# A change to a kernel

A Trainium2 kernel in raw Bass. Each change is traced through the code before it is run; then its result is given, and at the end why.

## The inputs

From the reference program:

~~~python
D_MODEL = 1024
BATCH = 1
SEQ = 256
DEPTH = 2
HEAD_DIM = 64
BRANCH_WIDTH = 512
N_BRANCH = 4
SSM_HEADS = 8
SSM_HEAD_DIM = 64
SSM_INNER = SSM_HEADS * SSM_HEAD_DIM
SSM_GROUPS = 2
SSM_STATE = 128
SSM_CONV = 4
SSM_CHUNK = 256
SSM_CONV_CH = SSM_INNER + 2 * SSM_GROUPS * SSM_STATE
FOX_HEADS = 8
MOBA_HEADS = 8
MOBA_BLOCK = 256
MOBA_TOPK = 3
MOBA_Q_BLOCK = 64
DSA_HEADS = 8
IDX_HEADS = 4
IDX_DIM = 64
DSA_TOPK = 256
Q_BLOCK = 128
ROPE_THETA = 10000.0
FFN_HIDDEN = -(-8 * D_MODEL // (3 * 256)) * 256
EPS = 1e-6
IN_SPLITS = (
    SSM_INNER, SSM_INNER, SSM_GROUPS * SSM_STATE, SSM_GROUPS * SSM_STATE, SSM_HEADS,
    FOX_HEADS * HEAD_DIM, FOX_HEADS * HEAD_DIM, FOX_HEADS * HEAD_DIM, FOX_HEADS,
    MOBA_HEADS * HEAD_DIM, MOBA_HEADS * HEAD_DIM, MOBA_HEADS * HEAD_DIM,
    DSA_HEADS * HEAD_DIM, DSA_HEADS * HEAD_DIM, DSA_HEADS * HEAD_DIM,
    IDX_HEADS * IDX_DIM, IDX_DIM, IDX_HEADS,
)
D_IN = sum(IN_SPLITS)
MEM_LEN = 256
NORM_EPS = 1e-6
def setup_inputs(seed=0):
    out = dict(first_inputs(seed))
    for name, value in second_inputs(seed + 1).items():
        if name != "x":
            out[name + "_2"] = value
    return out
def setup_inputs(seed=0):
    import zlib
    import numpy as np
    out = dict(_drawn_inputs(seed))
    spreads = {}
    factors = {'b_gate': 4.061,
     'mla_norm_q_2': 8.0,
     'mla_norm_kv_2': 5.012,
     'sg_ln_g_2': 3.588,
     'sg_ln_b_2': 8.0,
     'gla_b_gate_2': 5.486,
     'gla_norm_2': 2.746,
     'dn_norm_2': 3.48,
     'norm_xattn_2': 8.0,
     'norm_mem_2': 5.727}
    for name, (base, spread) in spreads.items():
        noise = np.random.default_rng([zlib.crc32(name.encode()), seed]).standard_normal(out[name].shape)
        drawn = base * np.exp(spread * noise) if base else spread * noise
        out[name] = jnp.asarray(drawn.astype(out[name].dtype))
    for name, factor in factors.items():
        out[name] = (out[name] * factor).astype(out[name].dtype)
    return out
~~~

## The kernel

This version passes the check below. Parts that the changes do not touch are left out, as marked.

~~~python
from contextlib import ExitStack
import numpy as np
import concourse.bass as bass
from concourse import mybir
F32 = mybir.dt.float32
F32R = mybir.dt.float32r
BF16 = mybir.dt.bfloat16
I32 = mybir.dt.int32
U32 = mybir.dt.uint32
ALU = mybir.AluOpType
ACT = mybir.ActivationFunctionType
AX_X = mybir.AxisListType.X
P = 128
SEQ = 256
NT = SEQ // P
# ... lines 16 to 25 left out
C_ID, C_U, C_MT, C_MQ, N_CONST = 0, 128, 640, 768, 896
# ... lines 27 to 54 left out
        same = r[:, None] // (2 * b) == r[None, :] // (2 * b)
# ... lines 56 to 64 left out
def column(ap, n):
    return ap.broadcast_to([ap.shape[0], n])
# ... lines 67 to 128 left out
def first_block(nc, ps, x, con, bfc, a):
    with ExitStack() as ctx:
        place = [29056]
        def at(name, shape, dt=F32, offset=None):
            size = int(np.prod(shape[1:])) * (2 if dt == BF16 else 4)
            if offset is None:
                offset = place[0]
                place[0] = (offset + size + 31) // 32 * 32
            return nc.alloc_sbuf_tensor_at("a_" + name, shape, dt, offset=offset)
# ... lines 138 to 142 left out
        ident = con[:, C_ID:C_ID + P]
        ident_bf, maskT_bf, maskQ_bf = (bfc[:, i, :] for i in range(3))
        tri = con[:, C_U:C_U + NT * SEQ].rearrange("p (t l) -> p t l", t=NT)
# ... lines 146 to 158 left out
        xd = at("xd", [P, 2, NT, W1], offset=base + 16512)
        y = at("y", [P, NT, W1], offset=base + 24704)
        base = place[0]
        ys = at("ys", [P, 4, 4, SEQ])
        rl = at("rl", [P, 4, 384], offset=base + 8192)
        hhi, hlo = (at(n, [P, SPLITS, 2 * SEQ], F32R, offset=base + i * 6144) for i, n in enumerate(("hhi", "hlo")))
        base = place[0]
        fq, fk, fv = at("fq", [P, 4, SEQ]), at("fk", [P, 4, SEQ]), at("fv", [P, NT, W1])
        dq, dk, dv = fq, fk, fv
        merged = at("merged", [P, KD, SEQ], offset=base)
        base = place[0]
        mq, mk, mv = at("mq", [P, 4, SEQ]), at("mk", [P, 4, SEQ]), at("mv", [P, NT, W1])
        sc8 = at("sc8", [P, 8, 384], offset=base + 4096)
        ahi, alo = (at(n, [P, 4, SEQ], F32R, offset=base + i * 4096) for i, n in enumerate(("ahi", "alo")))
        gpost2 = at("gpost2", [P, D], offset=base + 8192)
        probs = at("probs", [P, 8, SEQ])
        xm = probs[:, :, :].rearrange("p (t a) b -> p t (a b)", t=NT)
        base = place[0]
        pT = at("pT", [P, 8, SEQ])
        iqf = at("iqf", [P, 4, SEQ], offset=base)
        cb = at("cb", [P, 2, 384], offset=base + 4096)
        bhi, blo = (at(n, [P, 4, SEQ], F32R, offset=base + i * 4096) for i, n in enumerate(("bhi", "blo")))
        base = place[0]
        z = at("z", [P, NT, W1])
        gpost1 = at("gpost1", [P, D], offset=base)
        ffg = at("ffg", [P, 2, 2 * SEQ], offset=base)
        o = z
# ... lines 186 to 197 stand in the diff
        top8 = at("top8", [P, 8])
        nmx, rsum, rinv = at("nmx", [P, 2, 8]), at("rsum", [P, 2, 8]), at("rinv", [P, 8])
        ssq, msq, rstd = (at(n, [P, 5, 4]) for n in ("ssq", "msq", "rstd"))
        nhalf = at("nhalf", [P, 4])
        assert place[0] <= 229344, place[0]
        dst = dict(xbc=xbcp[:, :, 3:SEQ + 3], iqk=iqf, few=iqf[:, 2:4, :],
                   fq=fq, fk=fk, fv=fv, mq=mq, mk=mk, mv=mv, dq=dq, dk=dk, dv=dv, z=z)
        isct = [isc[:, 0:P], isc[:, P:3 * P]]
        pent = [pen[:, 0:P], pen[:, P:3 * P]]
        rlt = [rl[:, :, 0:P], rl[:, :, P:3 * P]]
        con1_in = sem("con1_in")
        par_in, small_in, gpost_in = sem("par_in"), sem("small_in"), sem("gpost_in")
        landed = [sem(f"landed{i}") for i in range(SLOTS)]
        hi_ok, lo_ok = sem("hi_ok"), sem("lo_ok")
        full, turn_ps, free_a, free_v = (sem(n) for n in ("full", "turn_ps", "free_a", "free_v"))
        par_ps, par_ok = sem("par_ps"), sem("par_ok")
        ssq_ok, msq_ok, rstd_ok = sem("ssq_ok"), sem("msq_ok"), sem("rstd_ok")
        xn_ok, x_ok, tr_ps, nhi_ok, nlo_ok = (sem(n) for n in ("xn_ok", "x_ok", "tr_ps", "nhi_ok", "nlo_ok"))
        conv_ok, silu_ok, init_ok = sem("conv_ok"), sem("silu_ok"), sem("init_ok")
        few_ps, spv, spe, rope_ok = (sem(n) for n in ("few_ps", "spv", "spe", "rope_ok"))
        lcat_ok, cum_ps, cum_ok = sem("lcat_ok"), sem("cum_ps"), sem("cum_ok")
        cb_ps, cb_ok, xs_ps, xs_ok = sem("cb_ps"), sem("cb_ok"), sem("xs_ps"), sem("xs_ok")
        dec_ps, dec_ok, sc_ok = sem("dec_ps"), sem("dec_ok"), sem("sc_ok")
        y_ps, y_free, yt_ok, yt_ps, yt_out = sem("y_ps"), sem("y_free"), sem("yt_ok"), sem("yt_ps"), sem("yt_out")
        ix_ps, ix_rl, isc_ok, pen_ok = sem("ix_ps"), sem("ix_rl"), sem("isc_ok"), sem("pen_ok")
        qk_ps, mx_ok, ex_ok, pt_ps = sem("qk_ps"), sem("mx_ok"), sem("ex_ok"), sem("pt_ps")
# ... lines 224 to 272 left out
        L = ps[:, 4:8, :].rearrange("p b (s w) -> p (b s) w", s=2)
# ... lines 274 to 283 left out
        with nc.Fori(0, DEPTH) as l:
            with nc.Block() as block:
                @block.sync
                def _(sp_):
# ... lines 288 to 295 left out
                    for h, (k, c, source) in enumerate(parts):
# ... lines 297 to 304 left out
                        if h == SLOTS - 1:
                            for i, name in enumerate(("dt_bias", "a_log", "d_skip", "fox_fbias")):
                                sp_.dma_start(small[:, i, :], a[name][bass.ds(l, 1)].broadcast_to([P, 8])
                                              ).then_inc(small_in, 16)
                        if h == H_BR:
                            sp_.wait_ge(ot_ps, 6)
                            sp_.dma_start(gpost1[:, :], a["norm_mix_post"][bass.ds(l, 1)].broadcast_to([P, D])
                                          ).then_inc(gpost_in, 16)
                            sp_.dma_start(gpost2[:, :], a["norm_ffn_post"][bass.ds(l, 1)].broadcast_to([P, D])
                                          ).then_inc(gpost_in, 16)
                @block.tensor
                def _(pe):
# ... lines 317 to 325 left out
                    def turned(e):
                        for t in range(NT):
                            pe.wait_ge(xn_ok, 2 * e + t + 1)
                            for k in range(KD):
                                c = (k % 2) * SEQ + t * P
                                mm = T.transpose(ps[:, 4 * e + k // 2, c:c + P], xm[:, t, k * P:(k + 1) * P], ident)
# ... lines 332 to 354 left out
                                    if t:
                                        mid(i)
                                    for k in range(KD):
                                        for j, (w, x_) in enumerate(triple(i)):
                                            mm = T.matmul(b[:, t * size:(t + 1) * size], x_[:, k, t * P:(t + 1) * P],
                                                          w[:, k, c:c + size], start=k == 0 and j == 0,
                                                          stop=k == KD - 1 and j == 2)
                                        between(i, t, k)
                            mm.then_inc(full, 1)
                    def turn(name, at_, n):
                        src = H_FEW if (name, at_) == ("iqk", 2) else \
                            [j for j in range(N_IN1) if any(p[3:] == (name, at_) for p in IN1[j][2])][0]
                        b = bank(("turn", name, at_))
                        pe.wait_ge(*freed[unit["in", src, 0]])
                        T.matmul(b[:, 0:n * SEQ], rot, dst[name][:, at_:at_ + n, :], start=True, stop=True
                                 ).then_inc(turn_ps, 1)
                    def gate(g):
                        pe.wait_ge(lo_ok, H_GATE + g + 1)
                        b = bank(("gate", g))
                        block_of(b[:, 0:SEQ], H_GATE + g, 0, False, 0)
                        mid(H_GATE + g)
                        block_of(b[:, SEQ:2 * SEQ], H_GATE + g, P, False, 1).then_inc(full, 1)
                    def few_turn():
                        pe.wait_ge(*freed[unit["in", H_FEW, 0]])
                        for t in range(NT):
                            mm = T.transpose(ps[:, 2, t * P:(t + 1) * P], iqf[:, 3, t * P:(t + 1) * P], ident)
                        mm.then_inc(few_ps, 1)
# ... lines 382 to 392 stand in the diff
                        pe.wait_ge(silu_ok, 1)
                        for g in range(2):
                            T.matmul(ps[:, 2 + g, 0:SEQ], xbc[:, 4 + g, 0:P], xbc[:, 6 + g, :], start=True, stop=True)
                            mm = T.matmul(ps[:, 2 + g, SEQ:384], xbc[:, 4 + g, P:SEQ], xbc[:, 6 + g, P:SEQ],
                                          start=True, stop=True)
                        mm.then_inc(cb_ps, 1)
                        for t in range(NT):
                            for b in range(4):
                                mm = T.transpose(ps[:, 4 + t, b * P:(b + 1) * P], xbc[:, b, t * P:(t + 1) * P], ident)
                        mm.then_inc(xs_ps, 1)
                    def decay(r, j):
                        if r == 0:
# ... lines 405 to 415 stand in the diff
                        pe.wait_ge(rope_ok, 2)
                        base = 64 * (h % 2)
                        T.matmul(ps[:, 4 + 2 * (h % 2), (h // 2) * P:(h // 2 + 1) * P],
                                 iqf[base:base + 64, h // 2, 0:P], iqf[base:base + 64, 2, 0:P], start=True, stop=True)
                        T.matmul(ps[:, 5 + 2 * (h % 2), (h // 2) * SEQ:(h // 2 + 1) * SEQ],
                                 iqf[base:base + 64, h // 2, P:SEQ], iqf[base:base + 64, 2, :],
                                 start=True, stop=True).then_inc(ix_ps, 1)
                    def scan_out():
                        pe.wait_ge(cb_ok, 1)
                        pe.wait_ge(sc_ok, 2)
                        for t in range(NT):
                            for h in range(8):
                                for s in range(t + 1):
                                    c = (t * P) if s == 0 else SEQ
                                    mm = T.matmul(ps[:, 2 + t, h * 64:(h + 1) * 64], sc8[:, h, c:c + P],
                                                  xd[:, 0, s, h * 64:(h + 1) * 64], start=s == 0, stop=s == t)
                        mm.then_inc(y_ps, 1)
                    def y_turn(t):
                        pe.wait_ge(yt_ok, 1)
                        if t:
                            pe.wait_ge(yt_out, t)
                        for b in range(4):
                            mm = T.transpose(ps[:, 3, b * P:(b + 1) * P], y[:, t, b * P:(b + 1) * P], ident)
                        mm.then_inc(yt_ps, 1)
                    def qk(n, s):
                        q, k, _, _ = ATT[n // 2]
                        qt = n % 2
                        w = P * (qt + 1)
                        if s == 0:
                            if n == 0:
                                pe.wait_ge(ix_rl, 1)
                                pe.wait_ge(*freed[unit["in", 13, 0]])
                            else:
                                pe.wait_ge(pt_a, n)
                                pe.wait_ge(pt_v, n)
                            if n == 2:
                                pe.wait_ge(rope_ok, 6)
                            if n == 4:
                                pe.wait_ge(rope_ok, 10)
                            if n >= 4:
                                pe.wait_ge(pen_ok, n - 3)
                        h = head(s)
                        base, blk = 64 * (h % 2), h // 2
# ... lines 459 to 468 stand in the diff
                        if s % 4 == 3:
                            mm.then_inc(qk_ps, 1)
                    def p_turn(n):
                        pe.wait_ge(ex_ok, 2 * n + 2)
                        for s in range(8):
                            for kt in range(n % 2 + 1):
                                mm = T.transpose(L[:, s, kt * P:(kt + 1) * P], probs[:, s, kt * P:(kt + 1) * P], ident)
                        mm.then_inc(pt_ps, 1)
                    def pv(n):
                        pe.wait_ge(pt_a, n + 1)
                        pe.wait_ge(pt_v, n + 1)
                        if n == 0:
                            pe.wait_ge(y_free, 1)
                        else:
                            pe.wait_ge(o_ok, n)
                        if n == 2:
                            pe.wait_ge(*freed[unit["in", 19, 0]])
                        if n == 4:
                            pe.wait_ge(*freed[unit["in", 25, 0]])
                        v = ATT[n // 2][2]
                        for s in range(8):
                            h = head(s)
                            for kt in range(n % 2 + 1):
                                mm = T.matmul(ps[:, 2, h * 64:(h + 1) * 64], pT[:, s, kt * P:(kt + 1) * P],
                                              v[:, kt, h * 64:(h + 1) * 64], start=kt == 0, stop=kt == n % 2)
                        mm.then_inc(o_ps, 1)
                    def o_turn(n):
# ... lines 496 to 500 left out
                        for b in range(4):
                            mm = T.transpose(ps[:, 3, b * P:(b + 1) * P], o[:, n % 2, b * P:(b + 1) * P], ident)
                        mm.then_inc(ot_ps, 1)
                    pe.wait_ge(par_in, 96)
                    T.transpose(ps[:, 4, 0:NPAR1], par[:, :], ident[0:NPAR1, 0:NPAR1]).then_inc(par_ps, 1)
# ... lines 506 to 610 left out
                def _(act):
# ... lines 612 to 666 left out
                    def exps(n, half):
# ... lines 668 to 675 left out
                        for s in range(4 * half, 4 * half + 4):
                            ins = S.activation(probs[:, s, 0:w], L[:, s, 0:w], ACT.Exp,
                                               bias=nmx[:, n % 2, s:s + 1], accum_out=rsum[:, n % 2, s:s + 1])
                        ins.then_inc(ex_ok, 1)
                    def p_out(n):
# ... lines 681 to 686 left out
                        S.copy(pT[:, 0:4, 0:w], L[:, 0:4, 0:w]).then_inc(pt_a, 1)
# ... lines 688 to 708 left out
                    for i in range(H_BR):
# ... lines 710 to 727 left out
                        if i == 8:
# ... lines 729 to 731 left out
                            S.activation(asg[:, 0:8], small[:, 1, :], ACT.Exp).then_inc(spe, 1)
# ... lines 733 to 806 left out
                def _(dve):
                    V = nc.vector
                    n_chain = [0]
                    def link(ins):
                        n_chain[0] += 1
                        ins.then_inc(dch, 1)
                        dve.wait_ge(dch, n_chain[0])
                    def lo(h):
                        dve.wait_ge(hi_ok, h + 1)
                        V.tensor_tensor(part(wlo, h), part(ring, h), part(whi, h).bitcast(F32), ALU.subtract
# ... lines 817 to 836 left out
                    def turned(e, gain):
                        for k in range(KD):
                            dve.wait_ge(nhi_ok, KD * e + k // 2 * 2 + 2)
                            ins = V.scalar_tensor_tensor(
                                nlo[:, k, :], ps[:, 4 * e + k // 2, (k % 2) * SEQ:(k % 2 + 1) * SEQ],
                                parT[:, gain + k:gain + k + 1], nhi[:, k, :].bitcast(F32), ALU.mult, ALU.subtract)
# ... lines 843 to 855 left out
                            else:
                                link(ins)
                    spt = sp[:, 5, :].rearrange("p (t c) -> p t c", t=NT)
                    def softplus_1():
                        dve.wait_ge(few_ps, 1)
                        dve.wait_ge(small_in, 64)
                        few = ps[:, 2, 0:SEQ].rearrange("p (t c) -> p t c", t=NT)
                        V.tensor_scalar(iw[:, :, :], few[:, :, C_IW:C_IW + 4], 0.5, None, ALU.mult)
                        v3 = sp[:, 0, :].rearrange("p (t c) -> p t c", t=NT)
                        V.tensor_tensor(v3[:, :, 0:8], few[:, :, C_DT:C_DT + 8],
                                        small[:, 0:1, :].broadcast_to([P, NT, 8]), ALU.add)
                        link(V.tensor_tensor(v3[:, :, 8:16], few[:, :, C_FF:C_FF + 8],
                                             small[:, 3:4, :].broadcast_to([P, NT, 8]), ALU.add))
                        link(V.tensor_scalar(v3[:, :, 8:16], v3[:, :, 8:16], -1.0, None, ALU.mult))
                        V.scalar_tensor_tensor(sp[:, 1, :], sp[:, 0, :], -1.0, sp[:, 0, :], ALU.mult, ALU.max
                                               ).then_inc(spv, 1)
                    def softplus_2():
                        dve.wait_ge(spe, 1)
                        ins = V.tensor_scalar(sp[:, 3, :], sp[:, 2, :], 1.0, None, ALU.add)
                        ins.then_inc(spv, 1)
                    def softplus_3():
                        dve.wait_ge(spv, 2)
                        dve.wait_ge(spe, 3)
                        link(V.tensor_scalar(sp[:, 1, :], sp[:, 3, :], -1.0, None, ALU.add))
                        link(V.tensor_tensor(sp[:, 1, :], sp[:, 2, :], sp[:, 1, :], ALU.subtract))
                        link(V.reciprocal(sp[:, 5, :], sp[:, 3, :]))
                        link(V.tensor_tensor(sp[:, 1, :], sp[:, 1, :], sp[:, 5, :], ALU.mult))
# ... lines 883 to 890 stand in the diff
                        r = turns.index(("turn", name, at_))
                        dve.wait_ge(turn_ps, r + 1)
                        if r:
                            dve.wait_ge(rope_ok, r)
                        V.tensor_tensor(rt[:, 0:n, :], ps[:, u % 2, 0:n * SEQ].rearrange("p (a b) -> p a b", a=n),
                                        sin.unsqueeze(1).broadcast_to([P, n, SEQ]), ALU.mult).then_inc(free_v, 1)
                        link(V.tensor_tensor(t, t, cos.unsqueeze(1).broadcast_to([P, n, SEQ]), ALU.mult))
# ... lines 898 to 904 stand in the diff
                        dve.wait_ge(xs_ps, 1)
                        xs = ps[:, 4:6, :].rearrange("p t (h c) -> p t h c", h=8)
                        xdt = xd[:, 0, :, :].rearrange("p t (h c) -> p t h c", h=8)
                        xsk = xd[:, 1, :, :].rearrange("p t (h c) -> p t h c", h=8)
                        for t in range(NT):
                            V.tensor_tensor(xdt[:, t], xs[:, t],
                                            spt[:, t, 0:8].unsqueeze(2).broadcast_to([P, 8, 64]), ALU.mult)
                            ins = V.tensor_tensor(xsk[:, t], xs[:, t],
                                                  small[:, 2, :].unsqueeze(2).broadcast_to([P, 8, 64]), ALU.mult)
                        ins.then_inc(xs_ok, 1)
                    def scores(r):
                        dve.wait_ge(cb_ok, 1)
                        dve.wait_ge(dec_ok, 4 * r + 4)
                        V.tensor_tensor(sc8[:, 4 * r:4 * r + 4, :], sc8[:, 4 * r:4 * r + 4, :],
                                        cb[:, r:r + 1, :].broadcast_to([P, 4, 384]), ALU.mult).then_inc(sc_ok, 1)
                    def y_sum():
                        dve.wait_ge(y_ps, 1)
                        dve.wait_ge(xs_ok, 1)
                        V.tensor_tensor(y[:, :, :], ps[:, 2:4, :], xd[:, 1, :, :], ALU.add).then_inc(y_free, 1)
                    def y_gated():
                        dve.wait_ge(y_free, 1)
                        dve.wait_ge(silu_ok, 2)
                        link(V.tensor_tensor(y[:, :, :], y[:, :, :], z[:, :, :], ALU.mult))
                        link(V.tensor_tensor(xd[:, 1, :, :], y[:, :, :], y[:, :, :], ALU.mult))
                        link(V.tensor_reduce(ssq[:, 1, :], xd[:, 1, :, :].rearrange("p t (g c) -> p (t g) c", g=2),
                                             AX_X, ALU.add))
                        mean_square(1, 0, 4, 256)
                    def y_normed():
                        dve.wait_ge(rstd_ok, 3)
                        y4 = y[:, :, :].rearrange("p t (g c) -> p (t g) c", g=2)
                        V.tensor_tensor(y4, y4, rstd[:, 1, :].unsqueeze(2).broadcast_to([P, 4, 256]), ALU.mult
                                        ).then_inc(yt_ok, 1)
                    def maxima(n, half):
# ... lines 938 to 942 left out
                        V.tensor_reduce(nmx[:, n % 2, a:b], L[:, a:b, 0:w], AX_X, ALU.max, negate=True
                                        ).then_inc(mx_ok, 1)
                    def p_out(n):
# ... lines 946 to 949 left out
                        V.tensor_copy(pT[:, 4:8, 0:w], L[:, 4:8, 0:w]).then_inc(pt_v, 1)
                    def o_norm(n):
# ... lines 952 to 956 left out
                        V.tensor_tensor(o[:, n % 2, :].rearrange("p (b a c) -> p b a c", a=2, c=64),
                                        ps[:, 2, :].rearrange("p (b a c) -> p b a c", a=2, c=64),
                                        rinv[:, :].rearrange("p (a b) -> p b a", a=2).unsqueeze(3)
                                        .broadcast_to([P, 4, 2, 64]), ALU.mult).then_inc(o_ok, 1)
# ... lines 961 to 979 left out
                        V.tensor_scalar(pent[t], isct[t], -2e38, NEG, ALU.is_gt, ALU.mult).then_inc(pen_ok, 1)
                    def branch_lo(n):
                        dve.wait_ge(yh_ok, n + 1)
                        hi_, lo_ = ybuf[n % 2]
                        V.tensor_tensor(lo_[:, :, :], ys[:, n, :, :], hi_[:, :, :].bitcast(F32), ALU.subtract
                                        ).then_inc(yl_ok, 1)
                    def gated(i):
                        n, m = i // 4, i % 4
                        if m == 0 and n < 2:
                            dve.wait_ge(sig_ok, n + 1)
                        elif m == 0:
                            dve.wait_ge(*freed[unit["gate", 4 * n + 3]])
                        dve.wait_ge(pr_ps, i + 1)
                        src = ps[:, 4 + i % 4, :].rearrange("p (b c) -> p b c", b=2)
                        gt = gates[:, 8 * n + 2 * m:8 * n + 2 * m + 2, :]
                        out = merged[:, 2 * m:2 * m + 2, :]
                        if n == 0:
                            V.tensor_tensor(out, src, gt, ALU.mult).then_inc(pr_free, 1)
                            return
                        if i > 4:
                            dve.wait_ge(mg_ok, i - 4)
                        V.tensor_tensor(rt[:, :, :], src, gt, ALU.mult).then_inc(pr_free, 1)
                        dve.wait_ge(pr_free, i + 1)
                        V.tensor_tensor(out, out, rt[:, :, :], ALU.add).then_inc(mg_ok, 1)
                    def merged_lo(m):
                        dve.wait_ge(mh_ok, m + 1)
# ... lines 1006 to 1012 stand in the diff
                    dve.wait_ge(par_ps, 1)
                    V.tensor_copy(parT[:, :], ps[:, 4, 0:NPAR1]).then_inc(par_ok, 1)
                    lo(0)
                    dve.wait_ge(par_ok, 1)
                    turned(0, PGM)
                    for i in range(H_BR):
                        for n in range(6):
                            if i == Q_STEP[n] + 1:
                                maxima(n, 1)
                            if i == Q_STEP[n] + 2:
                                p_out(n)
                            if i == Q_STEP[n] + 3:
                                o_norm(n)
                        lo(i + 1)
                        if 1 <= i <= 4:
                            convolve(2 * i - 2)
                            convolve(2 * i - 1)
                        if i == 6:
                            softplus_1()
                        if i == 9:
                            softplus_2()
                            softplus_3()
                        if i == 11:
                            cumulated()
                        if i == 12:
                            state_inputs()
# ... lines 1039 to 1093 left out
                    for i in range(H_FIN + 1, H_END):
# ... lines 1095 to 1105 left out
                        if 0 <= q < KH1 // 2:
                            dve.wait_ge(hh_ok, q + 1)
                            V.tensor_tensor(hidden_of(hlo, q), hid[:, 2 * q:2 * q + 2, :],
                                            hidden_of(hhi, q).bitcast(F32), ALU.subtract).then_inc(hs_ok, 1)
# ... lines 1110 to 1144 left out
def second_block(nc, ps, x, con, bfc, a):
    with ExitStack() as ctx:
# ... lines 1147 to 1158 left out
        ident = con[:, C_ID:C_ID + P]
        ident_bf, maskT_bf, maskQ_bf = (bfc[:, i, :] for i in range(3))
        tri = con[:, C_U:C_U + NT * SEQ].rearrange("p (t l) -> p t l", t=NT)
        upper = con[:, C_U:C_U + P]
        ones = column(con[:, C_U + P - 1:C_U + P], P)
# ... lines 1164 to 1183 left out
        lcat = sb("lcat", [P, NT, 132])
# ... lines 1185 to 1320 left out
        L = ps[:, 4:8, :].rearrange("p b (s w) -> p (b s) w", s=2)
        def system(t, h):
            return (h % 2) * 4 + t * 2 + h // 2
        with nc.Block() as block:
            @block.sync
            def _(sp_):
                sp_.dma_start(con2[:, :], a["constants_2"]).then_inc(con_in, 16)
                sp_.dma_start(pos[64:96, :], a["positions_2"].broadcast_to([32, SEQ])).then_inc(con_in, 16)
# ... lines 1329 to 1332 left out
                def link(ins):
                    n_chain[0] += 1
                    ins.then_inc(dch, 1)
                    dve.wait_ge(dch, n_chain[0])
# ... lines 1337 to 1360 left out
        with nc.Fori(0, DEPTH) as l:
            with nc.Block() as block:
                @block.sync
                def _(sp_):
# ... lines 1365 to 1378 left out
                    for w, (k, c, sources) in enumerate(chunks):
# ... lines 1380 to 1384 left out
                        if w == 0:
                            for i, name in enumerate(("dn_dt_bias_2", "dn_a_log_2")):
                                sp_.dma_start(small[:, i, :], a[name][bass.ds(l, 1)].broadcast_to([P, 4])
                                              ).then_inc(small_in, 16)
                            for i, name in enumerate(("gla_norm_2", "dn_norm_2")):
                                sp_.dma_start(hgain[:, i, :], a[name][bass.ds(l, 1)].broadcast_to([P, 64])
                                              ).then_inc(small_in, 16)
                            for i, name in enumerate(("sg_ln_g_2", "sg_ln_b_2")):
                                sp_.dma_start(lnp[:, i, :], a[name][bass.ds(l, 1)].broadcast_to([P, W2])
# ... lines 1394 to 1405 left out
                def _(pe):
# ... lines 1407 to 1413 left out
                    def transposed(u0, n):
                        pe.wait_ge(xn_ok, n)
                        for k in range(KD):
# ... lines 1417 to 1420 left out
                            for t in range(NT):
                                mm = T.transpose(b[:, (k % 2) * SEQ + t * P:(k % 2) * SEQ + (t + 1) * P],
                                                 xm[:, t, k * P:(k + 1) * P], ident)
# ... lines 1424 to 1462 left out
                    def b_turn(n):
                        pe.wait_ge(bt_in, n + 1)
                        for b in range(2):
                            for t in range(NT):
                                mm = T.transpose(ps[:, 3, b * SEQ + t * P:b * SEQ + (t + 1) * P],
                                                 ob[:, t, b * P:(b + 1) * P], ident)
                        mm.then_inc(bt_ps, 1)
                    pe.wait_ge(par_in, 144)
                    T.transpose(ps[:, 2, 0:NPAR2], par[:, :], ident[0:NPAR2, 0:NPAR2]).then_inc(par_ps, 1)
                    for g in range(4):
                        mm = T.transpose(ps[:, 3, g * P:(g + 1) * P], sgw[:, g, :], ident)
# ... lines 1474 to 1480 left out
                    for t in range(NT):
                        for b in range(2):
                            T.transpose(ps[:, 2, b * SEQ + t * P:b * SEQ + (t + 1) * P], cq[:, t, b * P:(b + 1) * P],
                                        ident)
                        mm = T.transpose(ps[:, 3, t * P:(t + 1) * P], ckv[:, t, :], ident)
# ... lines 1486 to 1507 left out
                    for s in range(8):
                        t, h = s // 4, s % 4
                        w = P * (t + 1)
                        T.matmul(L[:, s, 0:w], qT[:, h, t * P:(t + 1) * P], kT[:, h, 0:w], start=True, stop=False)
                        mm = T.matmul(L[:, s, w - P:w], ident_bf, maskQ_bf, start=False, stop=True)
# ... lines 1513 to 1515 left out
                    for s in range(8):
                        for k in range(s // 4 + 1):
                            mm = T.transpose(L[:, s, k * P:(k + 1) * P], probs[:, s, k * P:(k + 1) * P], ident)
# ... lines 1519 to 1552 left out
                    for t in range(NT):
                        T.matmul(ps[:, 3, 0:SEQ], lcat[:, t, 0:P], tri[:, t, :], start=t == 0, stop=t == NT - 1)
                    for t in range(NT):
                        T.matmul(ps[:, 2, 4 * t:4 * t + 4], upper, lcat[:, t, P:P + 4], start=True, stop=True)
                    T.matmul(ps[:, 2, 8:12], ones, lcat[:, 0, P:P + 4], start=True, stop=True).then_inc(cum_ps, 1)
# ... lines 1558 to 1590 left out
                    for t in range(NT):
                        for h in range(4):
                            s = system(t, h)
                            out = ps[:, 4 + s // 4, (s % 4) * P:(s % 4 + 1) * P]
                            T.matmul(out, column(lcat[:, t, P + h:P + h + 1], P), upper, start=True, stop=False)
                            T.matmul(out, ident_bf, maskT_bf, start=False, stop=True)
                            mm = T.matmul(ps[:, 6 + s // 4, (s % 4) * P:(s % 4 + 1) * P], column(beta[:, t, h:h + 1], P),
                                          ident, start=True, stop=True)
# ... lines 1599 to 1603 left out
                    for t in range(NT):
                        for b in range(2):
                            T.transpose(ps[:, 2, t * W2 + b * P:t * W2 + (b + 1) * P], dnc[:, 4 + b, t * P:(t + 1) * P],
                                        ident)
                    pe.wait_ge(bt_ok, 3)
                    for b in range(2):
                        mm = T.transpose(ps[:, 3, b * P:(b + 1) * P], dnc[:, 2 + b, 0:P], ident)
# ... lines 1611 to 1712 left out
                    for s in range(8):
                        t, h = s // 4, s % 4
                        for k in range(2):
                            mm = T.matmul(L[:, s, :], xq[:, 2 * h + k, t * P:(t + 1) * P], xk[:, 2 * h + k, :],
# ... lines 1717 to 1719 left out
                    for s in range(8):
                        for k in range(2):
                            mm = T.transpose(L[:, s, k * P:(k + 1) * P], probs[:, s, k * P:(k + 1) * P], ident)
# ... lines 1723 to 1725 left out
                    for b in range(8):
                        for t in range(NT):
                            for k in range(2):
                                mm = T.matmul(L[:, b, t * P:(t + 1) * P], xv[:, k, b * P:(b + 1) * P],
# ... lines 1730 to 1766 left out
                def _(act):
# ... lines 1768 to 1812 left out
                    def p_out(n):
                        act.wait_ge(pt_ps, n + 1)
                        if n:
                            mark(pt_a, A.copy(pT[:, 0:4, :], L[:, 0:4, :]))
                        else:
                            mark(pt_a, A.copy(pT[:, 0:4, 0:P], L[:, 0:4, 0:P]))
# ... lines 1819 to 1831 left out
                    A.activation(qT[:, 0:4, :], L[0:MLA_D, 0:4, :], ACT.Copy, scale=MLA_D ** -0.5)
                    A.copy(kT[0:64, :, :], L[0:64, 4:8, :])
# ... lines 1834 to 1841 left out
                    for s in range(8):
                        w = P * (s // 4 + 1)
                        i = A.activation(probs[:, s, 0:w], L[:, s, 0:w], ACT.Exp, bias=nmx[:, s:s + 1],
# ... lines 1845 to 1911 left out
                    for s in range(8):
                        i = A.activation(probs[:, s, :], L[:, s, :], ACT.Exp, bias=nmx[:, s:s + 1],
# ... lines 1914 to 1917 left out
                    mark(xo_ok, A.copy(oT[:, :, :], L[:, :, :]))
# ... lines 1919 to 1949 left out
                def _(dve):
# ... lines 1951 to 1953 left out
                    def link(ins):
                        n_chain[0] += 1
                        ins.then_inc(dch, 1)
                        dve.wait_ge(dch, n_chain[0])
# ... lines 1958 to 1972 left out
                    def maxima(n):
                        dve.wait_ge(qk_ps, n + 1)
                        if n:
                            mark(mx_ok, V.tensor_reduce(nmx[:, :], L[:, :, :], AX_X, ALU.max, negate=True))
                        else:
                            link(V.tensor_reduce(nmx[:, 0:4], L[:, 0:4, 0:P], AX_X, ALU.max, negate=True))
                            mark(mx_ok, V.tensor_reduce(nmx[:, 4:8], L[:, 4:8, :], AX_X, ALU.max, negate=True))
                    def p_out(n):
                        dve.wait_ge(pt_ps, n + 1)
                        mark(pt_v, V.tensor_copy(pT[:, 4:8, :], L[:, 4:8, :]))
                    def heads(t):
                        return t.rearrange("p t (h c) -> p (t h) c", c=64)
                    def head_norm(e, gate_, gain):
# ... lines 1986 to 1988 left out
                        link(V.tensor_tensor(heads(ob[:, :, :]), heads(ob[:, :, :]),
                                             rstd[:, e, :].unsqueeze(2).broadcast_to([P, 8, 64]), ALU.mult))
                        link(V.tensor_tensor(heads(gate_), heads(gate_),
                                             hgain[:, gain:gain + 1, :].broadcast_to([P, 8, 64]), ALU.mult))
# ... lines 1993 to 1996 left out
                    mark(par_ok, V.tensor_tensor(wsT[:, :, :], ps[:, 3, :].rearrange("p (g i) -> p g i", g=4),
                                                 upper.unsqueeze(1).broadcast_to([P, 4, P]), ALU.mult))
# ... lines 1999 to 2027 left out
                    link(V.tensor_tensor(t5, turn, trig[64:96, 1:2, :].broadcast_to([32, 5, SEQ]), ALU.mult))
                    link(V.tensor_tensor(qT[64:96, :, :], qT[64:96, :, :],
                                         trig[64:96, 0:1, :].broadcast_to([32, 5, SEQ]), ALU.mult))
                    link(V.tensor_tensor(qT[64:96, :, :], qT[64:96, :, :], t5, ALU.add))
                    mark(rope_ok, V.tensor_copy(kT[64:96, :, :], qT[64:96, 4:5, :].broadcast_to([32, 4, SEQ])))
# ... lines 2033 to 2038 left out
                    mark(bt_in, V.tensor_tensor(heads(ob[:, :, :]), ps[:, 2, :].rearrange("p (s c) -> p s c", c=64),
                                                rinv[:, :].unsqueeze(2).broadcast_to([P, 8, 64]), ALU.mult))
# ... lines 2041 to 2045 left out
                    link(V.tensor_tensor(v3[:, :, P:P + 4], dab[:, :, 0:4], small[:, 0:1, :].broadcast_to([P, NT, 4]),
# ... lines 2047 to 2051 left out
                    link(V.tensor_tensor(sv, sv, mean[:, :].unsqueeze(2).broadcast_to([P, NT, W2]), ALU.subtract))
# ... lines 2053 to 2058 left out
                    mark(ln_ok, V.tensor_tensor(sv, sv, lnp[:, 1:2, :].broadcast_to([P, NT, W2]), ALU.add))
# ... lines 2060 to 2066 left out
                    link(V.tensor_tensor(spb[:, 1, :], spb[:, 2, :], spb[:, 1, :], ALU.subtract))
# ... lines 2068 to 2072 left out
                    link(V.tensor_tensor(lcat[:, :, P:P + 4], r3[:, :, P:P + 4],
                                         asc[:, :].unsqueeze(1).broadcast_to([P, NT, 4]), ALU.mult))
                    mark(lc_ok, V.tensor_scalar(lcat[:, :, 0:P], r3[:, :, 0:P], -1.0 / 16.0, None, ALU.mult))
                    dve.wait_ge(mix_ps, 1)
                    dve.wait_ge(bt_ps, 1)
                    for t in range(NT):
                        link(V.tensor_tensor(tq[:, t, :].rearrange("p (g c) -> p g c", c=64),
                                             ps[:, 3, t * W2:(t + 1) * W2].rearrange("p (g c) -> p g c", c=64),
                                             parT[:, QS:QS + 4].unsqueeze(2).broadcast_to([P, 4, 64]), ALU.add))
                    mark(bt_in, V.tensor_tensor(ob[:, :, :], tq[:, :, :], uv[:, :, 0:W2], ALU.mult))
                    dve.wait_ge(l2_ps, 1)
                    mark(l2_in, V.tensor_scalar(l2r, L[:, 0:4, :], EPS, None, ALU.add))
# ... lines 2085 to 2087 left out
                    for n, b in enumerate((P,) + SUBL):
                        v = gcum[:, :].rearrange("p (n w) -> p n w", w=2 * b)
                        link(V.tensor_tensor(ed[:, n, :].rearrange("p (n w) -> p n w", w=2 * b), v,
                                             v[:, :, b - 1:b].broadcast_to([P, P // b, 2 * b]), ALU.subtract))
# ... lines 2092 to 2094 left out
                    mark(eg_in, V.tensor_tensor(egam[:, 2, :], gam[:, 2, :], gam[:, 0, :], ALU.subtract))
# ... lines 2096 to 2100 left out
                    link(V.tensor_tensor(qe, ed, gqk[:, 0:1, :].broadcast_to([P, 8, SEQ]), ALU.mult))
                    mark(lev_ok, V.tensor_tensor(ke, ed, gqk[:, 1:2, :].broadcast_to([P, 8, SEQ]), ALU.mult))
                    link(V.memset(SaT[:, :, :, :], 0.0))
                    for r in range(4):
                        dve.wait_ge(sa_ps, r + 1)
                        for i in range(2):
                            n = 2 * r + i
                            m = lmask[:, n, :].bitcast(U32).unsqueeze(1).unsqueeze(1).broadcast_to([P, 4, NT, P])
# ... lines 2109 to 2125 left out
                    link(V.tensor_tensor(heads(rv), ps[:, 2, :].rearrange("p (s c) -> p s c", c=64),
                                         beta[:, :, :].rearrange("p t h -> p (t h)").unsqueeze(2)
                                         .broadcast_to([P, 8, 64]), ALU.mult))
                    mark(tk_ok, V.tensor_tensor(kd.rearrange("p (h c) -> p h c", c=64),
                                                ps[:, 3, 0:W2].rearrange("p (h c) -> p h c", c=64),
                                                egam[:, 2, :].unsqueeze(2).broadcast_to([P, 4, 64]), ALU.mult))
# ... lines 2132 to 2134 left out
                    eye = ident.unsqueeze(1).broadcast_to([P, 8, P])
                    link(V.tensor_copy(X, eye))
                    link(V.tensor_copy(XT, eye))
                    for lv in range(7):
                        for p in range(2):
# ... lines 2140 to 2142 left out
                            mark(lm_ok, V.tensor_tensor(LTm[:, s, :], LT[:, s, :],
                                                        lmask[:, 6 - lv:7 - lv, :].broadcast_to([P, 4, P]), ALU.mult))
                        for p in range(2):
                            dve.wait_ge(zz_ps, 2 * lv + p + 1)
                            for i, m in enumerate((X, XT)):
                                v = m[:, 4 * p:4 * p + 4, :]
                                ins = V.tensor_tensor(v, v, ps[:, 4 + 2 * p + i, :].rearrange("p (s i) -> p s i", s=4),
                                                      ALU.subtract)
# ... lines 2151 to 2161 left out
                    def per_head(v):
                        return v.rearrange("p (b a) -> p b a", b=2).unsqueeze(3).broadcast_to([P, 2, 2, 64])
                    link(V.tensor_tensor(rinv[:, 0:4], beta[:, 1, :], egam[:, 1, :], ALU.mult))
                    link(V.tensor_tensor(by_head(tq[:, 0, :]), kS, per_head(rinv[:, 0:4]), ALU.mult))
                    mark(r1_ok, V.tensor_tensor(rv[:, 1, :], rv[:, 1, :], tq[:, 0, :], ALU.subtract))
# ... lines 2167 to 2198 left out
                    mark(pn_ok, V.tensor_tensor(probs[:, :, :], probs[:, :, :],
                                                rinv[:, :].unsqueeze(2).broadcast_to([P, 8, SEQ]), ALU.mult))
                    p_out(1)
                    residual(1)
                    def split(h):
                        dve.wait_ge(hi_ok, h + 1)
                        if h >= N_UP:
                            i = h - N_UP
                            V.tensor_tensor(hidden_of(hlo, i), hid[:, 2 * i:2 * i + 2, :],
                                            hidden_of(hhi, i).bitcast(F32), ALU.subtract)
                        mark(lo_ok, V.tensor_tensor(half_of(wlo, h), half_source(h), half_of(whi, h).bitcast(F32),
                                                    ALU.subtract))
# ... lines 2211 to 2213 left out
                    for k in range(KD):
                        dve.wait_ge(free, U_X7 + k // 2 + 1)
                        i = V.scalar_tensor_tensor(nlo[:, k, :], ps[:, (U_X7 + k // 2) % 2,
                                                                    (k % 2) * SEQ:(k % 2 + 1) * SEQ],
                                                   parT[:, QL + k:QL + k + 1], nhi[:, k, :].bitcast(F32),
                                                   ALU.mult, ALU.subtract)
# ... lines 2220 to 2270 left out
def build(nc, a, y):
    with ExitStack() as ctx:
        ps = ctx.enter_context(nc.psum_tensor("ps", [P, 8, 512], F32))
        x = ctx.enter_context(nc.sbuf_tensor("x", [P, NT, D], F32))
        con = ctx.enter_context(nc.sbuf_tensor("con", [P, N_CONST], F32))
# ... lines 2276 to 2322 left out
~~~

## The check

Each version is built for the chip and then run in the instruction-level simulator with its race detector on. The run must end, and the outputs must be finite and agree with the reference within bounds. A version can fail by a data race, a semaphore race, a deadlock, NaN or inf, wrong values, a read of memory that it has not written, or a refusal by the build. The simulator fills memory that was never written with NaN and refuses most reads of bytes that still belong to an earlier tile.

## Change 1, to the kernel above

~~~diff
--- before.py
+++ after.py
@@ -186,12 +186,12 @@
         rt = at("rt", [P, 2, SEQ])
         par, parT = at("par", [NPAR1, P]), at("parT", [P, NPAR1])
         small = at("small", [P, 4, 8])
-        nident = at("nident", [16, 16])
+        sel, nsel = at("sel", [P, 16], F32R), at("nsel", [P, 16], F32R)
         iw = at("iw", [P, NT, 4])
         sp = at("sp", [P, 6, NT * 16])
-        lcat = at("lcat", [P, NT, 16])
+        lcat = at("lcat", [P, NT, P])
         asg = at("asg", [P, 16])
-        cumT = at("cumT", [16, SEQ])
+        cumS = at("cumS", [P, SEQ], F32R)
         ncum = at("ncum", [P, NT, 16])
         isc = at("isc", [P, 384])
         pen = at("pen", [P, 384], BF16)
@@ -382,11 +382,11 @@
                     def cumulate():
                         pe.wait_ge(lcat_ok, 1)
                         for t in range(NT):
-                            T.matmul(ps[0:16, 2, 0:SEQ], lcat[:, t, :], tri[:, t, :], start=t == 0, stop=t == NT - 1)
+                            T.matmul(ps[:, 2, 0:SEQ], lcat[:, t, :], tri[:, t, :], start=t == 0, stop=t == NT - 1)
                         for t in range(NT):
                             for u in range(t + 1):
                                 mm = T.matmul(ps[:, 3, t * 16:(t + 1) * 16], tri[:, u, t * P:(t + 1) * P],
-                                              lcat[:, u, :], start=u == 0, stop=u == t)
+                                              lcat[:, u, 0:16], start=u == 0, stop=u == t)
                         mm.then_inc(cum_ps, 1)
                     def state_scores():
                         pe.wait_ge(cum_ok, 1)
@@ -405,11 +405,11 @@
                             pe.wait_ge(xs_ok, 1)
                         else:
                             pe.wait_ge(dec_ok, j + 1)
-                        pick = column(ident[0:16, 4 * r + j:4 * r + j + 1], P)
+                        pick = column(sel[:, 4 * r + j:4 * r + j + 1], P)
                         b = ps[:, 4 + j, :]
-                        T.matmul(b[:, 0:SEQ], pick, cumT[:, :], start=True, stop=False)
+                        T.matmul(b[:, 0:SEQ], pick, cumS[:, :], start=True, stop=False)
                         T.matmul(b[:, 0:P], ident_bf, maskT_bf, start=False, stop=True)
-                        T.matmul(b[:, SEQ:384], pick, cumT[:, P:SEQ], start=True, stop=False)
+                        T.matmul(b[:, SEQ:384], pick, cumS[:, P:SEQ], start=True, stop=False)
                         T.matmul(b[:, SEQ:384], ident_bf, maskT_bf, start=False, stop=True).then_inc(dec_ps, 1)
                     def index_scores(h):
                         pe.wait_ge(dec_ok, 8)
@@ -459,10 +459,10 @@
                         T.matmul(L[:, s, 0:w], q[base:base + 64, blk, qt * P:(qt + 1) * P],
                                  k[base:base + 64, blk, 0:w], start=True, stop=False)
                         if n < 2:
-                            T.matmul(L[:, s, 0:w], column(nident[:, 8 + h:9 + h], P), cumT[:, 0:w],
+                            T.matmul(L[:, s, 0:w], column(nsel[:, 8 + h:9 + h], P), cumS[:, 0:w],
                                      start=False, stop=False)
-                            T.matmul(L[:, s, 0:w], cumT[:, qt * P:(qt + 1) * P],
-                                     column(ident[0:16, 8 + h:9 + h], w), start=False, stop=False)
+                            T.matmul(L[:, s, 0:w], cumS[:, qt * P:(qt + 1) * P],
+                                     column(sel[:, 8 + h:9 + h], w), start=False, stop=False)
                         if n >= 4:
                             T.matmul(L[:, s, 0:w], ident_bf, pent[qt], start=False, stop=False)
                         mm = T.matmul(L[:, s, w - P:w], ident_bf, maskQ_bf, start=False, stop=True)
@@ -883,8 +883,10 @@
                         link(V.tensor_tensor(sp[:, 4, :], sp[:, 4, :], sp[:, 1, :], ALU.add))
                         V.tensor_scalar(asg[:, 0:8], asg[:, 0:8], -1.0, None, ALU.mult)
                         link(V.scalar_tensor_tensor(sp[:, 5, :], sp[:, 0, :], 0.0, sp[:, 4, :], ALU.max, ALU.add))
-                        V.tensor_tensor(lcat[:, :, :], spt, asg[:, :].unsqueeze(1).broadcast_to([P, NT, 16]), ALU.mult
-                                        ).then_inc(lcat_ok, 1)
+                        for c in (0, 32):
+                            ins = V.tensor_tensor(lcat[:, :, c:c + 16], spt,
+                                                  asg[:, :].unsqueeze(1).broadcast_to([P, NT, 16]), ALU.mult)
+                        ins.then_inc(lcat_ok, 1)
                     def rope(name, at_, n):
                         u = unit["turn", name, at_]
                         t = dst[name][:, at_:at_ + n, :]
@@ -898,7 +900,8 @@
                         V.tensor_tensor(t, t, rt[:, 0:n, :], ALU.add).then_inc(rope_ok, 1)
                     def cumulated():
                         dve.wait_ge(cum_ps, 1)
-                        V.tensor_copy(cumT[:, :], ps[0:16, 2, 0:SEQ])
+                        link(V.tensor_copy(cumS[:, :], ps[:, 2, 0:SEQ]))
+                        V.tensor_tensor(cumS[32:64, :], ps[32:64, 2, 0:SEQ], cumS[32:64, :].bitcast(F32), ALU.subtract)
                         V.tensor_scalar(ncum[:, :, :], ps[:, 3, 0:32].rearrange("p (t c) -> p t c", t=NT), -1.0, None,
                                         ALU.mult).then_inc(cum_ok, 1)
                     def state_inputs():
@@ -1006,7 +1009,12 @@
                         V.tensor_tensor(nlo[:, 2 * m:2 * m + 2, :], merged[:, 2 * m:2 * m + 2, :],
                                         nhi[:, 2 * m:2 * m + 2, :].bitcast(F32), ALU.subtract).then_inc(ml_ok, 1)
                     V.memset(nhalf[:, :], -0.5)
-                    V.tensor_scalar(nident[:, :], ident[0:16, 0:16], -1.0, None, ALU.mult)
+                    for out, sign in ((sel, 1.0), (nsel, -1.0)):
+                        V.tensor_scalar(out[0:32, :], ident[0:32, 0:16], sign, None, ALU.mult)
+                        V.tensor_scalar(out[32:64, :], ident[32:64, 32:48], sign, None, ALU.mult)
+                        V.tensor_scalar(out[64:P, :], ident[64:P, 0:16], sign, None, ALU.mult)
+                    V.memset(lcat[:, :, 16:32], 0.0)
+                    V.memset(lcat[:, :, 48:P], 0.0)
                     V.memset(asg[:, 8:16], -1.0).then_inc(init_ok, 1)
                     norm_in(0, 1, 1)
                     V.memset(xbcp[:, :, 0:3], 0.0).then_inc(init_ok, 1)
~~~

### Trace

1. The diff, hunk by hunk.
 - Allocation: `nident` [16,16] becomes `sel`, `nsel` [P,16] F32R. `lcat` grows to [P,NT,P], and `cumT` [16,SEQ] becomes `cumS` [P,SEQ] F32R.
 - `cumulate`: bank 2 output goes from 16 to 128 partitions; bank 3 takes `lcat[:, u, 0:16]`.
 - `decay`: stationary from `sel`, moving from `cumS`, banks 4 to 7.
 - `qk`, n < 2: `nsel`, `sel` and `cumS` in the L banks.
 - `softplus_3`: two writes of `lcat`, columns 0:16 and 32:48; `lcat_ok` on the second.
 - `cumulated`: linked copy of bank 2, then a subtract on partitions 32:64.
 - Setup: six `tensor_scalar` fills and two memsets of `lcat`.

2. Space. `nident` took 64 bytes per partition; `sel` and `nsel` take 64 each, so +64. `lcat` goes from 2*16*4 = 128 to 2*128*4 = 1024, so +896. `cumS` has 1024 bytes per partition, as `cumT` had. Growth is 960 bytes. `at` advances `place[0]` whatever the partition count, so the added partitions of `cumS` belong to nobody else. The bases are in omitted lines, so the total against 229344 cannot be formed.

3. Who fills `lcat` before PE reads all 128 columns as stationary? Writes: `V.memset(lcat[:, :, 16:32], 0.0)`, `V.memset(lcat[:, :, 48:P], 0.0)`, then c = 0 gives 0:16 and c = 32 gives 32:48. The union is 0:128 for both t, with no gap and no overlap. The memsets sit in the setup of each trip, many linked instructions before `lcat_ok`. The c = 0 write carries no increment but precedes the c = 32 write on VectorE's queue, which the Trainium skill's PSUM page describes as strict FIFO. The visible DRAIN alone would not make data visible, but PE reads only after `lcat_ok`, incremented by the last producer, and each DVE op follows the earlier one through the pipe. Coverage is complete.

4. Inputs of the two products: `spt` is `sp[:, 5, :]`, written by the linked `scalar_tensor_tensor`. `asg` is scaled before that link. Both products only read them, so the second adds no hazard.

5. `cumulate` by hand. t = 0: stationary [128,128], moving `tri[:, 0, :]` [128,256], start; t = 1: stop. Output is 256 fp32 columns, half of bank 2. Rows 0..15 hold the cumulative sums, rows 32..47 the same sums, the rest exact zeros. The bank 3 product keeps N = 16, t*16 columns, as `ncum` reads 0:32.

6. Does widening bank 2 from one quadrant to four collide with another reader? The earlier printed reader is `softplus_1`, on `ps[:, 2, 0:SEQ]`, all partitions. It is on VectorE well before `lcat_ok`, for which PE waits. The next printed writer is `state_scores`, behind `pe.wait_ge(cum_ok, 1)`. `cum_ok` rides on the third instruction of `cumulated`, after both bank 2 reads. Both ends are gated.

7. `cumulated`: `link(V.tensor_copy(cumS[:, :], ps[:, 2, 0:SEQ]))` writes all 128 rows rounded to F32R. The subtract reads `cumS[32:64, :]` that the copy wrote. Would a same-engine read be stale? `link` increments `dch` and waits for the new count, so the read follows completion. The link count is taken from `n_chain`, so one more link renumbers the later ones on its own.

8. Values. Row 32+j becomes ps minus hi(ps), the residual, since rows j and 32+j carry the same sum. Rows 48..63 become 0 - 0. Rows 0..15 stay hi. Operands: one PSUM and one SBUF input, both starting at partition 32, output at 32; at most one PSUM tensor input, and no pair of SBUF inputs in different quadrants. The in-place write is element on element.

9. `sel` by hand. `ident[0:32, 0:16]` puts 1 at (j, j) for j < 16 and zeros in rows 16..31. `ident[32:64, 32:48]` puts 1 at (32+j, j), zeros in rows 48..63. `ident[64:P, 0:16]` is zero. So column c of `sel` selects rows c and 32+c; `nsel` is its negative. All 128 rows are written. `sel` is written in setup and read after `cum_ok`, later on the same engine. Read of `ident` needs the same constants as the old line did.

10. `decay`, r = 0, j = 0: column 0, product over 128 rows = hi_0 + lo_0. r = 1, j = 3: column 7. Moving `cumS[:, :]` is 256 wide and `cumS[:, P:SEQ]` 128 wide, output 0:256 and 256:384. Rows and widths agree. The bf16 mask adds afterwards in PSUM as fp32, with flags unchanged. `xs_ok` and `dec_ok` waits remain. The consumer of `cumS` follows `cum_ok` through `state_scores`; the omitted lines only concern placement of calls.

11. `qk`, n = 0, w = 128: -cum[key] from `nsel` with `cumS[:, 0:128]`, cum[query] from `cumS[:, 0:128]` as stationary with `column(sel, 128)`. n = 1, w = 256: `cumS[:, 128:256]` with `column(sel, 256)`. Column 8+h reaches 15, inside 16. Signs match the old pair. M is 128 every time, and both operands are F32R in each product.

12. Is a zero-step F32R operand refused? Both `column(sel...)` as stationary and as moving have step 0. The printed passing code shows such columns only in F32; the Trainium skill does not say that F32R forbids it. Counts are even. This remains a small uncertainty about the build.

13. Precision. hi plus residual restores nearly all fp32 bits, multiplied by exact ±1. Should the VectorE copy not round, the residual would be zero and the product coarse. The kernel's own splits subtract a `bitcast(F32)` view of an F32R-written tile, which rests on a rounding write, though the printed lines do not show whether VectorE writes any of the hi parts. No magnitude here threatens the bound otherwise.

14. Weighing. Coverage of `lcat`, `sel` and `cumS`, the bank 2 ordering and the index algebra all close. The riskiest new access is the in-place subtract on `cumS[32:64, :]`, closed by `link(V.tensor_copy(cumS[:, :], ps[:, 2, 0:SEQ]))`. What is left is the unformed space total and the zero-step F32R operands. The forecast is a pass.

Verdict before the run: it passes the check (chance of passing: 80 in 100).

### Result

The version passed the check. It also gave the right result on a Trainium2 chip.

## Why change 1 passed

A near version failed with a data race:

~~~text
PsumBankConflict: PSUM bank conflict (core 0): PE WRITE(ps) and the earlier PE WRITE(ps) both use PSUM bank 6, partitions 0-31, and nothing orders them: the earlier instruction is PE instruction #967 and engine PE is only synchronized with PE instructions through #920. PSUM collision: two Tensor Engine matmuls from different row tiles (stationary operands at SBUF partitions 64 and 0, tiling mode 64x128) write the same PSUM bank quadrant (partitions 0-127 and 0-127) without ordering. The PE array runs different row tiles of one tiling mode concurrently; on trn2 this is NRT error 1004 (PSUM_COLLISION) at 4 or more fp32 columns per matmul and silently wrong sums at 1-2 columns.
[cut]
~~~

From that version to this one (the hunks that bear on the fault; one other is left out):

~~~diff
--- before.py
+++ after.py
@@ -187,10 +187,10 @@
         par, parT = at("par", [NPAR1, P]), at("parT", [P, NPAR1])
         small = at("small", [P, 4, 8])
-        sel, nsel = at("sel", [48, 16], F32R), at("nsel", [48, 16], F32R)
+        sel, nsel = at("sel", [P, 16], F32R), at("nsel", [P, 16], F32R)
         iw = at("iw", [P, NT, 4])
         sp = at("sp", [P, 6, NT * 16])
-        lcat = at("lcat", [P, NT, 48])
+        lcat = at("lcat", [P, NT, P])
         asg = at("asg", [P, 16])
-        cumS = at("cumS", [48, SEQ], F32R)
+        cumS = at("cumS", [P, SEQ], F32R)
         ncum = at("ncum", [P, NT, 16])
         isc = at("isc", [P, 384])
@@ -383,5 +383,5 @@
                         pe.wait_ge(lcat_ok, 1)
                         for t in range(NT):
-                            T.matmul(ps[0:48, 2, 0:SEQ], lcat[:, t, :], tri[:, t, :], start=t == 0, stop=t == NT - 1)
+                            T.matmul(ps[:, 2, 0:SEQ], lcat[:, t, :], tri[:, t, :], start=t == 0, stop=t == NT - 1)
                         for t in range(NT):
                             for u in range(t + 1):
@@ -1012,6 +1012,8 @@
                     for out, sign in ((sel, 1.0), (nsel, -1.0)):
                         V.tensor_scalar(out[0:32, :], ident[0:32, 0:16], sign, None, ALU.mult)
-                        V.tensor_scalar(out[32:48, :], ident[32:48, 32:48], sign, None, ALU.mult)
+                        V.tensor_scalar(out[32:64, :], ident[32:64, 32:48], sign, None, ALU.mult)
+                        V.tensor_scalar(out[64:P, :], ident[64:P, 0:16], sign, None, ALU.mult)
                     V.memset(lcat[:, :, 16:32], 0.0)
+                    V.memset(lcat[:, :, 48:P], 0.0)
                     V.memset(asg[:, 8:16], -1.0).then_inc(init_ok, 1)
                     norm_in(0, 1, 1)
~~~

The easiest break was in `qk` for n < 2. Its first product takes 64 stationary rows, `q[base:base + 64, ...]`, so for odd heads it starts at partition 64. The `nsel`/`cumS` products then add into the same `L[:, s, 0:w]` with no wait between.

In the near version `sel`, `nsel` and `cumS` had 48 rows. The message gives tiling mode 64x128 and stationary operands at partitions 64 and 0: two row tiles of one mode in bank 6. The pair is likely the first product of slot 4 and the `nsel` product after it. `L` puts slots 4 and 5 in bank 6; `head(s)` is left out. `index_scores` also writes bank 6 from partition 64, but it waits for `dec_ok` 8 after `decay`.

`sel, nsel = at("sel", [P, 16], F32R), ...` and `cumS` at `[P, SEQ]` make these products span all 128 rows, so they are no row tile of the 64-row mode. The zero-filled `lcat[:, :, 48:P]` and `out[64:P, :]` make the extra rows add nothing. The old 16-row `nident`/`cumT` products were likewise not in the 64-row mode.

The rule, in the PSUM page of the Trainium skill and in the message: different row tiles of one tiling mode must not write one bank and quadrant unordered.

The trace in hindsight. The forecast was right. Steps 3, 8 and 9 supply what full height needs: `lcat` covers columns 0:128, and rows 64 to 127 of `sel` are zero. But no step asked which row tile each product occupies. Step 11 went through `qk` and checked columns, signs and M, not the 64-row product at partition 64 that shares the bank. Step 14's "riskiest new access" was the linked subtract, while the near version broke on row height. The result settles the doubts of step 2 (space total, bases left out), step 12 (zero-step F32R operands) and, as far as the bounds go, step 13 (rounding on the VectorE write). Step 10 left the placement of calls to omitted lines.

To carry over. When a change alters the number of contraction rows of a matmul that accumulates into a bank shared with other matmuls, work out each one's start partition and row-tile height, and check that no two unordered ones are different row tiles of one mode.
